# A change to a kernel

A Trainium2 kernel in Tile. Each change is traced through the code before it is run; then its result is given, and at the end why.

## The inputs

From the reference program:

~~~python
D_MODEL = 1024
BATCH = 1
SEQ = 128
DEPTH = 1
DEC_BATCH = 1
DEC_SEQ = 512
PAST_LEN = 256
GRID_W = 64
ML_HEADS = 4
ML_HEAD_DIM = D_MODEL // ML_HEADS
ML_WIDTH = ML_HEADS * ML_HEAD_DIM
DA_HEADS = 8
DA_HEAD_DIM = D_MODEL // (2 * DA_HEADS)
DA_V_DIM = 2 * DA_HEAD_DIM
DA_QK_WIDTH = 2 * DA_HEADS * DA_HEAD_DIM
DA_WIDTH = DA_HEADS * DA_V_DIM
D_FF = 2816
N_MOD = 9
N_GATE_COLS = 4 * ML_HEADS
CHUNK = 128
Q_BLOCK = 128
ROPE_BASE = 10000.0
EPS = 1e-6
IN_SIZES = (ML_WIDTH, ML_WIDTH, ML_WIDTH, ML_WIDTH, N_GATE_COLS,
            DA_QK_WIDTH, DA_QK_WIDTH, DA_WIDTH, D_MODEL, D_MODEL)
D_IN = 4 * ML_WIDTH + N_GATE_COLS + 2 * DA_QK_WIDTH + DA_WIDTH + 2 * D_MODEL
kernel_name = 'diffusion_hybrid_mlstm_diffattn_step'
~~~

The reference program's inputs, by name, type and shape:

~~~text
x_prompt: float32 [1, 128, 1024]
x_sample: float32 [1, 512, 1024]
c: float32 [1, 1024]
cache_k: float32 [1, 1, 256, 8, 2, 64]
cache_v: float32 [1, 1, 256, 8, 128]
state_C: float32 [1, 1, 2, 4, 256, 256]
state_n: float32 [1, 1, 2, 4, 256]
state_m: float32 [1, 1, 2, 4]
c_ctx: float32 [1024]
w_ada: float32 [1, 1024, 9216]
b_ada: float32 [1, 9216]
g_norm: float32 [1, 3, 1024]
ffn1_w1: float32 [1, 1024, 2816]
ffn1_w3: float32 [1, 1024, 2816]
ffn1_w2: float32 [1, 2816, 1024]
ffn2_w1: float32 [1, 1024, 2816]
ffn2_w3: float32 [1, 1024, 2816]
ffn2_w2: float32 [1, 2816, 1024]
w_in: float32 [1, 1024, 9232]
b_gate: float32 [1, 16]
g_qn: float32 [1, 64]
g_kn: float32 [1, 64]
lam_q1: float32 [1, 64]
lam_k1: float32 [1, 64]
lam_q2: float32 [1, 64]
lam_k2: float32 [1, 64]
g_sub: float32 [1, 128]
g_mh: float32 [1, 4, 256]
w_br_m: float32 [1, 1024, 1024]
w_br_d: float32 [1, 1024, 1024]
w_out: float32 [1, 1024, 1024]
~~~

## The kernel

This version passes the check below. Parts that the changes do not touch are left out, as marked.

~~~python
from contextlib import ExitStack, contextmanager
import concourse.bass as bass
import concourse.tile as tile
from concourse import mybir
from concourse._compat import with_exitstack
F32 = mybir.dt.float32
F32R = mybir.dt.float32r
BF16 = mybir.dt.bfloat16
AF = mybir.ActivationFunctionType
ALU = mybir.AluOpType
AX = mybir.AxisListType
PSUM = bass.MemoryType.PSUM
# ... lines 13 to 19 left out
KT = D // 128
# ... lines 21 to 26 left out
def tile_trunk(ctx: ExitStack, tc: tile.TileContext, a: dict):
# ... lines 28 to 68 left out
    rawp = ctx.enter_context(tc.tile_pool(name="raw", bufs=2))
    wp = ctx.enter_context(tc.tile_pool(name="wring", bufs=2))
# ... lines 71 to 73 left out
    def dma(out, in_):
        ins = nc.sync.dma_start(out=out, in_=in_)
        if in_order[0]:
            tc.keep_in_program_order(ins)
        return ins
    def load(pool, shape, src, **kw):
        t = pool.tile(shape, F32, **kw)
        dma(t, src)
        return t
    right = ExitStack()
    ntmp = right.enter_context(tc.tile_pool(name="ntmp", bufs=1, side="right"))
    def residual():
        stack = ExitStack()
        pool = stack.enter_context(tc.tile_pool(name="x1", bufs=1, side="right", reuse_waits="tile"))
# ... lines 88 to 108 left out
    def half(hf):
        return slice(hf * HALF, (hf + 1) * HALF)
    def load_raw(src):
        return load(rawp, [128, 2048], src, tag="raw", name="raw")
    def split_into(h, lo, src, raw=None):
        raw = load_raw(src) if raw is None else raw
# ... lines 115 to 117 left out
    def split_w(src, pool=None, tag="w", raw=None):
        p = pool or wp
        h = p.tile([128, 2048], F32R, tag=tag + "H", name="wH")
        lo = p.tile([128, 2048], F32R, tag=tag + "L", name="wL")
        return split_into(h, lo, src, raw)
    def mm3(ps, lh, ll, rh, rl, first, last):
        mm(ps, lh, rh, start=first, stop=False)
        mm(ps, lh, rl, start=False, stop=False)
        mm(ps, ll, rh, start=False, stop=last)
# ... lines 127 to 129 left out
        def tile(self, shape, dtype, tag, name):
            i = self.order.pop(0)
            self.order.append(i)
            return self.pool.tile(shape, dtype, tag=f"b{i}", name=name)
# ... lines 134 to 137 left out
    def rstd_of(pool, ss, inv_n, shape, tag, bufs=1, ytag=None, ybufs=1):
# ... lines 139 to 165 left out
            ps = psum.tile([128, 512], F32, tag="mm", name="ps_ss")
# ... lines 167 to 171 left out
            pool.tile([128, KT, T], F32R, tag="hH", name="hH"),
            pool.tile([128, KT, T], F32R, tag="hL", name="hL"),
# ... lines 174 to 190 left out
        return psum.tile([128, 512], F32, tag="mm", name="ps_f")[:, :HALF]
    class Granule:
        def __init__(self, nk, fetch):
            self.nk, self.fetch = nk, fetch
        def load(self):
            self.raw = rawp.tile([128, 2048], F32, tag="raw", name="raw")[:, : 512 * self.nk].rearrange("p (k n) -> p k n", n=256)
            self.loaded = self.fetch(self.raw)
            return self.loaded
        def two(self, pool, tag, n, bufs):
            return [pool.tile([128, n], F32R, tag=tag + c, name="w" + tag, bufs=bufs)[:, : n // 4 * self.nk] for c in "HL"]
        def parts(self, fp):
            nk, raw = self.nk, self.raw
            lo, hi = raw[:, :, 0:128], raw[:, :, 128:256]
# ... lines 204 to 245 left out
    class Winograd:
        begun = None
        def operand_sums(self, pair):
# ... lines 249 to 268 left out
            def low(i, r):
                kh, hf = places[i][0]
                ks = slice(2 * r, 2 * r + 2)
                next_of_vec(SS[i][:, 1, ks], a[r][kh][hf], SS[i][:, 0, ks].bitcast(F32), ALU.subtract)
# ... lines 273 to 277 left out
            def of(*todo):
# ... lines 279 to 290 left out
        def copy_of(self, p, tag, bufs=1, **kw):
# ... lines 292 to 434 left out
            def f(raw):
                n = b1 - b0
                for h in range(2):
                    ins = dma(raw[:, h * n : (h + 1) * n], self.w2[b0:b1, :, h, 256 * j : 256 * j + 256].rearrange("b p n -> p b n"))
                return ins.ins
# ... lines 440 to 630 left out
    class Columns:
        def __init__(self, n):
            self.todo, self.then, self.next, self.left = list(range(n)), {}, [], [8] * (n // 8)
        def place(self, n, csil, load, ahead=2):
            self.n, self.csil, self.load, self.ahead = n, csil, load, ahead
            self.fetch()
# ... lines 637 to 640 left out
        def tile(self, behind=None):
            self.n -= 1
            n, (raw, junk) = self.todo.pop(0), self.next.pop(0)
            ct = 16 + n
            with ExitStack() as st:
                if behind is not None:
                    st.enter_context(tc.issue_after(behind.ins))
                for v in range(2):
                    placed(vec.tensor_tensor_reduce(
                        out=junk, in0=raw, in1=self.csil[:, v, :], op0=ALU.mult, op1=ALU.add, scale=1.0, scalar=0.0,
                        accum_out=mod[:, ct, v : v + 1],
                    ))
            self.fetch()
            m = n // 8
            self.left[m] -= 1
            if self.left[m] == 0:
                j = slice(16 + 8 * m, 24 + 8 * m)
                tt(vec, mod[:, j, :], mod[:, j, :], b_ada[:, j, None].to_broadcast([128, 8, 2]), ALU.add)
                if m in self.then:
                    self.then[m]()
# ... lines 661 to 663 left out
    with ExitStack() as ph:
        fp = ph.enter_context(tc.tile_pool(name="ffn1", bufs=1))
        psum = Banks(ph.enter_context(tc.tile_pool(name="ps1", bufs=1, space=PSUM)))
# ... lines 667 to 674 left out
        class Opening:
# ... lines 676 to 678 left out
            def load(self, k):
                self.raw[k] = load(fp, [128, 2048], a["w_ada_k"][k], tag=("s1", "s2", "s4", "SO")[k % 4], name="raw_a")
            def bank(self, i, name):
                order, psum.order = psum.order, [i]
                t = psum.tile([128, 512], F32, tag="mm", name=name)
# ... lines 684 to 726 left out
                ps = psum.tile([128, 512], F32, tag="mm", name="ps_a")
# ... lines 728 to 740 left out
                ps = psum.tile([128, 512], F32, tag="mm", name="ps_at")
# ... lines 742 to 746 left out
            def norm(self, hf, d):
                c0 = hf * HALF
                h, lo = hs.hh(d, hf)
# ... lines 750 to 758 left out
        raws = [rawp.tile([128, 2048], F32, tag="raw", name="raw") for _ in range(2)]
# ... lines 760 to 771 left out
        def step(ps, k, hf, between=None):
            h, lo = hs.hh(k, hf)
# ... lines 774 to 790 left out
        psum.order = [4, 5, 6]
# ... lines 792 to 815 left out
        psum.order = [0, 1, 2, 3, 4, 5, 6, 7]
        first = acc()
        psum.order = [4, 5, 6]
# ... lines 819 to 857 left out
        psum.order = [4, 5, 6, 7, 0, 1, 2, 3]
# ... lines 859 to 876 left out
        def whole_units(w, gate, order):
            for f, hf in order:
                p = acc_tile(psum)
                for k in range(KT):
                    mm3(p, w.w(0, k, f), w.w(1, k, f), *hs.hh(k, hf), k == 0, k == KT - 1)
# ... lines 882 to 897 left out
        def load_columns(src):
            raw = ada_p[0].tile([128, D], F32, tag="raw", name="raw_a", bufs=2)
            nc.gpsimd.dma_start(out=raw, in_=src)
            return raw, ada_p[1]
        ada = ExitStack()
        ada_p = []
        def begin_columns():
            with tc.issue_after(hs.work[1][0].split_at):
                fourth()
            x_stack.close()
            pool = ada.enter_context(tc.tile_pool(name="ada", bufs=1, side="right", reuse_waits="tile"))
            csil = pool.tile([128, 2, D], F32, name="csil")
            dma(csil, a["c_rows"].partition_broadcast(128))
# ... lines 911 to 913 left out
            columns.place(11, csil, load_columns)
        box = {}
        places = []
        def add_pair(g):
            ps = slice(2 * g, 2 * g + 2)
# ... lines 919 to 922 left out
        def freed():
                t = hp.tile([128, 2, 2, 4, HALF], F32, tag="hL", name="ada").rearrange("p a b c n -> p (a b c n)")
                raws[:] = [t[:, :D], t[:, D : 2 * D]]
                junks[0] = t[:, 2 * D : 2 * D + D // 2].bitcast(BF16)
                columns.place(4, places[0], load_columns_down)
        def modulation(i, at):
            adds(i, at)
            if i < 20:
# ... lines 931 to 934 left out
                elif at and i == 18:
                    csil = fp.tile([128, 2, D], F32, tag="gB", name="csil")
                    places.append(csil)
                    dma(csil, csil_dram.partition_broadcast(128))
                    ada.close()
                    box["x"] = residual()
            elif at or 20 < i < 24 or i >= 28:
                if (i, at) == (20, 1):
# ... lines 943 to 946 left out
                    raws.insert(0, raws.pop())
                    junks[:] = [g[:, 2 * D :].bitcast(BF16)]
                    columns.place(9, places[0], load_columns_down, 4)
                for _ in range(TILES.get((i, at), 0)):
                    columns.tile(hs.at_vec)
        raws, junks = [], []
        def load_columns_down(src):
            raws.append(raws.pop(0))
            nc.gpsimd.dma_start(out=raws[0], in_=src)
# ... lines 956 to 960 left out
        def to_mixing(d, hf):
# ... lines 962 to 964 left out
            if d % 2:
                dma(x_dram[:, d - 1 : d + 1, half(hf)], box["x"][1][:, d - 1 : d + 1, half(hf)])
# ... lines 967 to 969 left out
        def norm2(psum, hf):
            rs = stats[hf].rstd(psum)
            xa, (hH, hL), shift = box["x"][1], hh2, m_of(3)
            for g in range(4):
                xs = xa[:, 2 * g : 2 * g + 2, half(hf)]
                tt(vec, xs, xs, rs[:, None, :].to_broadcast([128, 2, HALF]), ALU.mult)
                for d in (2 * g, 2 * g + 1):
                    for s0, s1, j in SEGS[hf]:
                        xd, sc, sh = xa[:, d, s0:s1], scale[:, 1, d, j : j + 1], shift[:, d, j : j + 1]
                        act(hH[:, d, s0:s1], xd, AF.Identity, scale=sc, bias=sh)
# ... lines 980 to 983 left out
                ins = tt(vec, hL[:, 2 * g : 2 * g + 2, half(hf)], xs, hH[:, 2 * g : 2 * g + 2, half(hf)].bitcast(F32), ALU.subtract)
# ... lines 985 to 991 left out
    hH, hL = hh2
    def tok_unit(psum, w, i, evac):
        wh, wl = w
        p = psum.tile([128, 512], F32, tag="mm", name="ps_t")
        p = p[:, :256]
        tok = slice(i * 128, (i + 1) * 128)
        for k in range(KT):
            mm3(p, hH[:, k, tok], hL[:, k, tok], wh[:, k * 256 : (k + 1) * 256], wl[:, k * 256 : (k + 1) * 256], k == 0, k == KT - 1)
        evac(p, i)
    def tok_group(psum, jobs, between):
        ps = [psum.tile([128, 512], F32, tag="mm", name="ps_t")[:, :256] for _ in jobs]
        for k in range(KT):
            for ((wh, wl), i, _), p in zip(jobs, ps):
                tok = slice(i * 128, (i + 1) * 128)
                mm3(p, hH[:, k, tok], hL[:, k, tok], wh[:, k * 256 : (k + 1) * 256], wl[:, k * 256 : (k + 1) * 256], k == 0, k == KT - 1)
            between(k)
        for (_, i, evac), p in zip(jobs, ps):
            evac(p, i)
    def feat_unit(psum, w, mt, hf, evac, z=None):
        cs = half(hf)
        p = psum.tile([128, 512], F32, tag="mm", name="ps_p")
# ... lines 1013 to 1015 left out
        evac(p, mt, hf)
    def feat_step(p, w, mt, cs, z, k):
        wh, wl = w
        zH, zL = z[k] if z else (hH[:, k], hL[:, k])
        col = k * 256 + mt * 128
        mm3(p, wh[:, col : col + 128], wl[:, col : col + 128], zH[:, cs], zL[:, cs], k == 0, k == KT - 1)
    class Fill:
        def __init__(self):
            self.q = []
# ... lines 1025 to 1037 stand in the diff
        def low(self):
            if self.lows:
                self.lows.pop(0)()
                return True
        def prefetch(self, i):
            self.high(i)
# ... lines 1044 to 1068 stand in the diff
            for _ in range(n):
                self.one()
        def pace(self, us, slots):
            self.due, self.rate = 0.0, us / slots
        def slot(self, least=1, weight=1.0):
            self.due += self.rate * weight
            while self.q and (least > 0 or self.due > 1.4):
                self.one()
                least -= 1
        def drain(self, keep=0):
            while len(self.q) > keep:
# ... lines 1080 to 1085 stand in the diff
        ]
    aT_dram = dp.tile([128, KT, T], F32, name="aT_dram")
    zT_dram = dp.tile([128, KT, T], F32, name="zT_dram")
    v_dram = dp.tile([4, 128, 5, 256], F32, name="v_dram")
    o_dram = dp.tile([128, KT, T], F32, name="o_dram")
    gm_dram = dp.tile([128, KT, T], F32, name="gm_dram")
# ... lines 1092 to 1097 left out
    mix = ctx.enter_context(ExitStack())
    gq_p = mix.enter_context(tc.tile_pool(name="mlgate", bufs=1))
    ident = load(gq_p, [128, 128], a["ident"], name="ident")
    identr = gq_p.tile([128, 128], F32R, name="identr")
    vec.tensor_copy(identr, ident)
    cols = gq_p.tile([128, 5, 4, 8], F32, name="cols")
    decay = gq_p.tile([128, 64, 5], F32, name="decay")
    att = ExitStack()
    qk = att.enter_context(tc.tile_pool(name="qk", bufs=1))
    psum = att.enter_context(tc.tile_pool(name="ps2", bufs=5, space=PSUM))
    ps_s = att.enter_context(tc.tile_pool(name="ps2s", bufs=1, space=PSUM))
    fill = Fill()
    def gate_products():
        raw = load(rawp, [128, KT, 128], a["w_g"], tag="raw", name="wg_raw")
        wgH = wide_p.tile([128, KT, 128], F32R, tag="BH", name="wgH", bufs=2)
        wgL = wide_p.tile([128, KT, 128], F32R, tag="BL", name="wgL", bufs=2)
        act(wgH, raw, AF.Copy)
        tt(vec, wgL, raw, wgH.bitcast(F32), ALU.subtract)
        ps = ps_s.tile([128, 1536], F32, tag="sc", name="ps_g")
        def step(hf, k):
            cs = half(hf)
            mm3(ps[:, 512 * hf : 512 * hf + HALF], wgH[:, k, :], wgL[:, k, :], hH[:, k, cs], hL[:, k, cs], k == 0, k == KT - 1)
        return ps, step
    def gate_rows(gt, ps):
# ... lines 1122 to 1126 left out
        for hf in range(2):
            cs = half(hf)
# ... lines 1129 to 1151 left out
        for d0, fl in ((0, False), (32, True)):
            r = slice(d0, d0 + 4)
# ... lines 1154 to 1160 left out
        for t, srcs in ((Ml, M), (bl, b)):
            vec.tensor_copy(t[0:32], srcs[0:32, 127::128])
            vec.tensor_copy(t[32:64], srcs[32:64, 0::128])
# ... lines 1164 to 1196 left out
    def gate_cols():
        j, Q = Q_at[0]
        for i0, n in ((0, 4), (4, 1)):
            p = psum.tile([128, 4, 128], F32, tag="mm", name="ps_c")
            for i in range(n):
                tr(p[:, i, :], Q[:, (i0 + i) * 128 : (i0 + i + 1) * 128], ident)
            vec.tensor_copy(
                cols[:, i0 : i0 + n, 2 * j : 2 * j + 2, :].rearrange("p i q (d h) -> p i (q d) h", d=2),
# ... lines 1205 to 1213 stand in the diff
        sq = rope_place("q")
        act(sq, raw, AF.Square)
        ss = rope_p[0].tile([128, 20], F32, tag="ss", name="ss", bufs=2)
        vec.tensor_reduce(out=ss, in_=sq.rearrange("p t (g d) -> p (t g) d", d=64), axis=AX.X, op=ALU.add)
        rs = rstd_of(rope_p[0], ss, 1.0 / 64, [128, 20], "qk")
# ... lines 1219 to 1234 left out
    def project_q(pr, now=lambda f: f()):
        def make():
            q_tok[pr] = t = (ap if pr % 2 else qk).tile([128, 5, 256], F32, tag="qtok", name="q_tok")
            def evac(p, i):
                act(t[:, i, :], p, AF.Copy)
                if i == 4:
                    now(lambda: qk_norm_rope(t, tabs[0]))
            return evac
        return a["w_dq"][pr], make
    def project_k(pr, now=lambda f: f()):
        def make():
            t = (ap if pr % 2 else qk).tile([128, 5, 256], F32, tag="ktok", name="k_tok")
            k_tok[pr] = t
            def evac(p, i):
                act(t[:, i, :], p, AF.Copy)
                def whole():
                    qk_norm_rope(t, tabs[1])
                    nc.sync.dma_start(out=a["new_k"][:, pr * 256 : (pr + 1) * 256], in_=t[:, 4, :])
                if i == 4:
                    now(whole)
            return evac
        return a["w_dk"][pr], make
    def project_v(pr):
        def make():
            v_tok[pr] = t = ap.tile([128, 7, 256], F32, tag="vtok", name="v_tok", bufs=2)
            nc.sync.dma_start(out=t[:, 4:6, :], in_=a["cache_v"][:, :, pr * 256 : (pr + 1) * 256])
            def evac(p, i):
                act(t[:, i if i < 4 else 6, :], p, AF.Copy)
                if i == 4:
                    nc.sync.dma_start(out=a["new_v"][:, pr * 256 : (pr + 1) * 256], in_=t[:, 6, :])
            return evac
        return a["w_dv"][pr], make
    class Head:
        def __init__(self, hd):
            self.hd = hd
            self.pr, self.h = divmod(hd, 2)
# ... lines 1271 to 1274 left out
        def pack_queries(self):
            hs = slice(self.h * 128, (self.h + 1) * 128)
            qv = q_tok[self.pr][:, :, hs].rearrange("p t (c d) -> p t c d", c=2)
# ... lines 1278 to 1280 left out
        def pack_keys(self):
            hs = slice(self.h * 128, (self.h + 1) * 128)
            kv = self.kv = k_tok[self.pr][:, :, hs].rearrange("p t (c d) -> p t c d", c=2)
# ... lines 1284 to 1286 left out
        def turn_features(self, pk, dst, key, ev):
            for i0, n in ((0, 2), (2, 2), (4, 1)):
                p = psum.tile([128, 2, 2, 128], F32R, tag="mm", name="ps_qkT")
# ... lines 1290 to 1293 left out
                o = 768 if key and i0 == 4 else i0 * 128
                ev(dst[:, :, o : o + n * 128].rearrange("p c (i t) -> p c i t", i=n), p[:, :, :n, :].bitcast(F32))
        def queries(self):
# ... lines 1297 to 1304 left out
            ck = load(ap, [128, 2, 256], a["cache_kd"][:, self.hd], tag="asq", name="ck")
# ... lines 1306 to 1312 left out
        def scores(self, qi):
            s = ps_s.tile([128, 1536], F32, tag="sc", name="sc")
            qs = slice(qi * 128, (qi + 1) * 128)
            qT, kH, kL = self.qT, self.kH, self.kL
            for c in range(2):
                if qi < 4:
# ... lines 1319 to 1326 left out
            if qi < 4:
# ... lines 1328 to 1332 left out
            self.s[qi] = sv, 768 if qi < 4 else 128, mn, sm, rc
        def soft(self, qi):
            sv, w, mn, sm, rc = self.s[qi]
            p0 = ap.tile([128, 768], F32, tag="p0", name="p0", bufs=2)
            p1 = ap.tile([128, 768], F32, tag="p1", name="p1")
            for c, p in enumerate((p0, p1)):
                self.exp = act(p[:, :w], sv[:, c, :], AF.Exp, bias=mn[:, c : c + 1], scale=-1.0, accum_out=sm[:, c : c + 1])
            self.s[qi] = p0, p1, w, sm, rc
        def mix(self, qi):
            p0, p1, w, sm, rc = self.s[qi]
# ... lines 1343 to 1346 left out
            self.s[qi] = (p0, rc)
        def turn(self, qi):
            p0, rc = self.s[qi]
            nk = 6 if qi < 4 else 1
# ... lines 1351 to 1353 left out
                p = psum.tile([128, 4, 128], F32, tag="mm", name="ps_wT")
# ... lines 1355 to 1357 left out
            self.s[qi] = (wT, rc)
        def values(self, qi):
            wT, rc = self.s.pop(qi)
            nk = 6 if qi < 4 else 1
            p = psum.tile([128, 512], F32, tag="mm", name="ps_o")
            p = p[:, :128]
            for k in range(nk):
                kk = k if qi < 4 else 6
                mm(p, wT[:, k, :], v_tok[self.pr][:, kk, self.h * 128 : (self.h + 1) * 128], start=k == 0, stop=k == nk - 1)
            ts(self.ao[:, qi, :], p, rc[:, 0:1], ALU.mult)
# ... lines 1368 to 1375 left out
        def finish(self):
            aT = ap.tile([128, T], F32, tag="asq", name="aT")
            for i0, n in ((0, 4), (4, 1)):
                p = psum.tile([128, 4, 128], F32, tag="mm", name="ps_aT")
# ... lines 1380 to 1382 left out
            nc.sync.dma_start(out=aT_dram[:, self.hd, :], in_=aT)
    def gate_evac(dst, g, pool):
        def f(p, mt, hf):
            t = pool().tile([128, HALF], F32, tag="stage", name="stage", bufs=2)
            act(t, p, AF.Copy)
# ... lines 1388 to 1396 stand in the diff
    def pairs(tag, name):
        return [pair(tag, i, name) for i in range(4)]
    def load_columns_raw(src):
        t = rawp.tile([128, 2048], F32, tag="raw", name="raw_a")
        dma(t[:, :D], src)
        return t[:, :D], t[:, D : D + D // 2].bitcast(BF16)
    mqT, mkT = {}, {}
    def load_queries(h):
        mqT[h] = pair("q", h, "mqT")
        nc.sync.dma_start(out=mqT[h], in_=mq_dram[:, 2 * h : 2 * h + 2, :])
    def load_keys(h):
        mkT[h] = pair("k", h, "mkT")
        nc.sync.dma_start(out=mkT[h], in_=mk_dram[:, 2 * h : 2 * h + 2, :])
    def v_evac(h):
        def f(p, i):
            t = ap.tile([128, HALF], F32, tag="stage", name="stage", bufs=2)
            act(t[:, 0:256], p, AF.Copy)
            nc.sync.dma_start(out=v_dram[h][:, i, :], in_=t[:, 0:256])
        return f
    def feature(src, evac):
        fill.granule(src, lambda: feat_units(psum, evac()))
    def token(project):
        src, make = project
# ... lines 1420 to 1437 stand in the diff
        def __init__(self, kh, hf):
            self.k0, self.cs = 4 * kh, half(hf)
        def __getitem__(self, at):
            return (hH, hL)[at[1]][:, self.k0 + at[2], self.cs]
    class Gates(Winograd):
        at_sigmoid = None
        def __init__(self, fp, tmp, psum):
# ... lines 1445 to 1447 left out
            qk = [(a[n], dst, h, f) for h in range(4) for n, dst, f in (("w_mq", mq_dram, self.query), ("w_mk", mk_dram, self.plain))]
            o = [(a["w_mo"], o_dram, h, self.opening) for h in range(4)]
            self.work = []
            for src, dst, g, f in gate[:5] + qk[:3] + o[:1] + qk[3:5] + o[1:2] + qk[5:7] + o[2:3] + qk[7:] + o[3:] + gate[5:]:
                gr = Granule(4, lambda raw, src=src[g]: dma(raw, src))
                if f == self.query:
                    gr.scaled = dict(scale=0.0625)
                self.work.append([gr, lambda i: self.ops[i], self.done(dst, g, f), lambda i: None])
        def place_of_fourth(self):
            return self.fp.tile([128, 2, 4, HALF], F32R, tag="s6", name="S")
        def plain(self, t, p, u):
            if u is None:
# ... lines 1460 to 1462 left out
        def query(self, t, p, u):
            if u is None:
# ... lines 1465 to 1467 left out
        def opening(self, t, p, u):
            if self.at_sigmoid is None:
                with tc.issue_after(at_rope[0].ins):
                    tc.keep_in_program_order(nc.scalar.preload_act_table_set("sigmoid_and_others"))
            if u is not None:
# ... lines 1473 to 1475 left out
        def done(self, dst, g, out):
            def f(mt, hf, p, u):
                t = self.tmp.tile([128, HALF], F32, tag=("nsq", "nt")[mt], name="g_out", bufs=2)
                out(t, p, u)
                nc.sync.dma_start(out=dst[:, 2 * g + mt, half(hf)], in_=t)
            return f
    ropes, tabs, nlam, gs, rope_p = [], [], [None], [None], [None]
    wide = ExitStack()
    wide_p = wide.enter_context(tc.tile_pool(name="wide", bufs=1))
    G = Gates(wide_p, ntmp, psum)
    (src_q, e_q), (src_k, e_k) = project_q(0, ropes.append), project_k(0, ropes.append)
# ... lines 1487 to 1498 left out
    heads = [Head(hd) for hd in range(8)]
    gates = ExitStack()
    tok_group(psum, [(w_q, i, e_q) for i in (2, 3, 4)], lambda k: None)
# ... lines 1502 to 1506 left out
    x_stack.close()
    tok_group(psum, [(w_k, i, e_k) for i in (2, 3, 4)], lambda k: None)
# ... lines 1509 to 1512 left out
    def tables():
        tab0 = rope_p[0].tile([128, 4, 4, 64], F32, tag="pk", name="tab0", bufs=2)
        cosT, sinT, lamv = tab0[:, 0], tab0[:, 1], tab0[:, 2]
        g_q, g_k = (load(qk, [128, 64], a[n].partition_broadcast(128), name=n) for n in ("g_qn", "g_kn"))
# ... lines 1517 to 1520 left out
        gs[0] = load(qk, [128, 1], a["g_sub"], name="gs")
        ts(gs[0], gs[0], 1.0 - LAM_INIT, ALU.mult)
        ldot = qk.tile([128, 2], F32, name="ldot")
# ... lines 1524 to 1528 left out
        lexp = qk.tile([128, 2], F32, name="lexp")
        act(lexp, ldot, AF.Exp)
        nlam[0] = qk.tile([128, 1], F32, name="nlam")
        stt(nlam[0], lexp[:, 1:2], -LAM_INIT, lexp[:, 0:1], ALU.add, ALU.subtract)
        for nm, g in (("q", g_q), ("k", g_k)):
            A = qk.tile([128, 4, 64], F32, name="ropeA" + nm)
            B = qk.tile([128, 4, 64], F32, name="ropeB" + nm)
# ... lines 1536 to 1539 left out
            tabs.append((A, B, g))
    early = ExitStack()
    rope_p[0] = early.enter_context(tc.tile_pool(name="early", bufs=1, side="right", reuse_waits="tile"))
    def between(i, at):
# ... lines 1544 to 1546 left out
        elif (i, at) == (4, 1):
            early.close()
            pool = ada.enter_context(tc.tile_pool(name="adag", bufs=1, side="right", reuse_waits="tile"))
# ... lines 1550 to 1552 left out
            columns.place(len(IN_GATES), csil, load_columns)
        elif (i, at) == (len(G.work) - 2, 0):
            fill.q[0][3] = load_raw(fill.q[0][0])
        elif (i, at) == (len(G.work) - 1, 1):
            natural_log_exp()
            fill.prefetch(0)
        if (i, at) in IN_GATES:
            columns.tile(G.at_vec)
    IN_GATES = [(i, 1) for i in range(5, 17)]
    ada = ExitStack()
    G.products(G.work, between, narrow=2)
    wide.close()
    ada.close()
    right.close()
    ap = att.enter_context(tc.tile_pool(name="att", bufs=1, reuse_waits="tile"))
    rope_p[0] = ap
    gt = gates.enter_context(tc.tile_pool(name="gates", bufs=1))
    heads[0].pack()
    fill.units(3)
    heads[0].queries()
    fill.units(2)
    heads[0].keys(0)
    fill.units(2)
# ... lines 1576 to 1579 left out
    fill.units(2)
    fill.eager = False
    ROWS = {(0, 0): 1, (1, 0): 1, (1, 1): 1, (2, 0): 2}
    def aside(hd, qi, part):
        if hd == 0:
            for _ in range(ROWS.get((qi, part), 0)):
                next(rows, None)
        if part == 0:
            with written():
                fill.low()
        if part == 1 and hd == 1 and qi in (1, 2):
            gate_load(qi - 1)
        if part == 0 and hd == 1 and qi in (2, 3):
            gate_cols()
    one = (1, 0)
    UNITS = {hd: (one,) * 5 + ((1, 1, 1),) for hd in range(7)}
    UNITS[5] = UNITS[6] = (one,) * 5 + ((1, 1, 0),)
    UNITS[7] = (one,) * 4 + ((0, 0), (0, 0))
    late = None
    for hd in range(8):
        H = heads[hd]
        for qi in range(5):
            n = UNITS[hd][qi]
            with written():
                H.scores(qi)
                if qi > 0:
                    H.turn(qi - 1)
                H.soft(qi)
            aside(hd, qi, 0)
            fill.units(n[0])
            with written():
                H.mix(qi)
            if late is not None:
                late()
                late = None
            if qi > 0:
                with written():
                    H.values(qi - 1)
            if qi == 3 and hd < 7:
                with written():
                    heads[hd + 1].pack()
# ... lines 1621 to 1628 stand in the diff
        n = UNITS[hd][-1]
        with written():
            H.turn(4)
        if hd < 7:
            N = heads[hd + 1]
            N.queries()
            fill.units(n[0])
# ... lines 1636 to 1639 left out
            fill.units(n[1])
            N.keys(1)
            with written():
                fill.ahead()
            fill.units(n[2])
            late = H.finish
        else:
            fill.eager = True
            fill.units(1)
            H.values(4)
            H.finish_norm()
            fill.drain(2)
# ... lines 1652 to 1658 stand in the diff
    ada_p = ada.enter_context(tc.tile_pool(name="ada2", bufs=1, side="right"))
    mp = ml.enter_context(tc.tile_pool(name="ml", bufs=1, reuse_waits="tile"))
    psum = ml.enter_context(tc.tile_pool(name="ps3", bufs=8, space=PSUM, reuse_waits="tile"))
    mask = load(mp, [128, 2, 128], a["mask"], name="mask")
    fill.pace(0.6, 1)
    class Memory:
# ... lines 1665 to 1667 left out
        def load(self, fetch=nc.sync.dma_start):
            h = self.h
            self.P = mp.tile([128, 5, 2, 128], F32, tag="P", name="P", bufs=2)
            self.va = mp.tile([128, 5, 258], F32, tag="va", name="va", bufs=2)
            for d in range(2):
                fetch(
                    out=self.P[:, :, d, :], in_=nm_dram[32 * d + h].partition_broadcast(128).rearrange("p (c t) -> p c t", c=5)
                )
            fetch(out=self.va[:, :, 0:256], in_=v_dram[h])
            vec.memset(self.va[:, :, 256:257], 1.0)
            vec.memset(self.va[:, :, 257:258], 0.0)
            with ExitStack() as st:
              if h == 1:
                st.enter_context(tc.issue_after(mem[0].at_P.ins))
              for d in range(2):
                tt(vec, self.P[:, :, d, :], self.P[:, :, d, :], mask[:, d, None, :].to_broadcast([128, 5, 128]), ALU.add)
            self.ktok = mp.tile([128, 5, 256], F32, tag="ktok", name="mktok", bufs=2)
            self.hs = mp.tile([128, 5, 256], F32, tag="hs", name="hs", bufs=2)
        def load_c(self):
            self.C = [load(mp, [128, 2, 258], a["c_aug"][d, self.h], tag=f"C{d}", name="C", bufs=2) for d in range(2)]
        def prep(self, i):
            h = self.h
            q, k = mqT[h], mkT[h]
            tok = slice(i * 128, (i + 1) * 128)
            p = psum.tile([128, 512], F32, tag="mm", name="ps_k")
            for dt in range(2):
                tr(p[:, dt * 128 : (dt + 1) * 128], k[:, dt, tok], ident)
            act(self.ktok[:, i, :], p[:, 0:256], AF.Copy)
            p = psum.tile([128, 512], F32, tag="mm", name="ps_st")
            p = p[:, :128]
            for dt in range(2):
                mm(p, k[:, dt, tok], q[:, dt, tok], start=dt == 0, stop=dt == 1)
# ... lines 1700 to 1702 left out
        def cell(self, i, d, accumulate, inter, update):
            h = self.h
            hd = 4 * d + h
            va, hs, C = self.va, self.hs, self.C[d]
            p1 = psum.tile([128, 512], F32, tag="mm", name="ps_n1")
            p1 = p1[:, :258]
            mm(p1, self.P[:, i, d, :], va[:, i, :], start=True, stop=True)
            tok = slice(i * 128, (i + 1) * 128)
            num = p1
            if inter:
                p2 = psum.tile([128, 512], F32, tag="mm", name="ps_n2")
                p2 = p2[:, :258]
                for dt in range(2):
                    mm(p2, mqT[h][:, dt, tok], C[:, dt, :], start=dt == 0, stop=dt == 1)
                num = mp.tile([128, 258], F32, tag="num", name="num", bufs=3)
                self.nums.append(act(num, p2, AF.Copy, scale=cols[:, i, 2, hd : hd + 1]))
                tt(vec, num, p1, num, ALU.add)
            if update:
                wv_ = mp.tile([128, 258], F32, tag="wv", name="wv", bufs=2)
                act(wv_, va[:, i, :], AF.Copy, scale=cols[:, i, 1, hd : hd + 1])
# ... lines 1723 to 1727 left out
                    p3 = psum.tile([128, 512], F32, tag="mm", name="ps_u")
# ... lines 1729 to 1739 left out
            ts(den, num[:, 256:257], cols[:, i, 3, hd : hd + 1], ALU.max)
# ... lines 1741 to 1756 left out
        def finish(self, i):
            hs, so = self.hs, self.so
            stt(hs[:, i, :], hs[:, i, :], self.rs[:, i : i + 1], self.g, ALU.mult, ALU.mult)
            p = psum.tile([128, 512], F32, tag="mm", name="ps_hT")
            for dt in range(2):
                tr(p[:, dt * 128 : (dt + 1) * 128], hs[:, i, dt * 128 : (dt + 1) * 128], ident)
            tok = slice(i * 128, (i + 1) * 128)
            tt(vec, so[:, :, tok], p[:, 0:256].rearrange("p (a b) -> p a b", a=2), so[:, :, tok], ALU.mult)
            if self.h == 3:
                for dt in range(2):
                    z = zHL[6 + dt]
                    act(z[0][:, tok], so[:, dt, tok], AF.Copy)
                    tt(vec, z[1][:, tok], so[:, dt, tok], z[0][:, tok].bitcast(F32), ALU.subtract)
            elif i == 4:
                nc.sync.dma_start(out=zT_dram[:, 2 * self.h : 2 * self.h + 2, :], in_=so)
    def split_part(src, dst):
        act(dst[:, 0], src, AF.Copy)
        tt(vec, dst[:, 1], src, dst[:, 0].bitcast(F32), ALU.subtract)
        return dst[:, 0], dst[:, 1]
    aHL = []
    def attended():
        k = len(aHL)
        if k % 3 == 0:
            attended.raw = load(rawp, [128, min(3, KT - k), T], aT_dram[:, k : min(k + 3, KT), :], tag="raw", name="a_raw")
        if k < 4:
            t = in_pools["k"].tile([128, 2, T], F32R, tag=f"k{k}", name="aHL")
# ... lines 1783 to 1785 left out
        aHL.append(split_part(attended.raw[:, k % 3], t))
    mem = [Memory(h) for h in range(4)]
    in_order[0] = True
    mem[0].load(dma)
    mem[0].load_c()
    csil2 = ada_p.tile([128, 2, D], F32, name="csil")
# ... lines 1792 to 1797 stand in the diff
    for i in range(5):
        mem[0].prep(i)
        fill.slot(0, 0.5)
    for h in range(4):
        m = mem[h]
        later = [[] for _ in range(10)]
        if h < 3:
            mem[h + 1].load()
            for i in range(5):
                later[3 + i].append(lambda i=i: mem[h + 1].prep(i))
        if h > 0:
            for i in range(5):
                later[4 + i].append(lambda i=i: mem[h - 1].finish(i))
        if h == 3:
            for k in range(KT):
                later[2 + k].append(attended)
        later[9].append(m.gate)
        steps = [(s, 0, s >= 2, True, s < 3) if d == 0 else (3 - s, 1, s >= 2, True, s < 3) for s in range(4) for d in range(2)]
        steps += [(4, d, d == 1, False, True) for d in range(2)]
        for n, (st, then) in enumerate(zip(steps, later)):
# ... lines 1818 to 1822 left out
            fill.slot(0)
        m.stats()
    fill.drain()
# ... lines 1826 to 1829 left out
    def gate_of(src, g, mt, hf, **kw):
        if (mt, hf) == (0, 0):
            sig[0] = kw.pop("pool").tile([128, 2, T], F32, name="sig", **kw)
            nc.sync.dma_start(out=sig[0], in_=src[:, 2 * g : 2 * g + 2, :])
            act(sig[0], sig[0], AF.Sigmoid)
        return sig[0][:, mt, half(hf)]
    def d_evac(g):
        def f(p, mt, hf):
            t = gate_of(gd_dram, g, mt, hf, pool=mp, tag=("ktok", "P", "va", "hs")[g], bufs=2)
            ml_vec[0] = tt(vec, y1[g][:, mt, half(hf)], p, t, ALU.mult)
        return f
    ml_vec = [None]
    for g in range(4):
        fill.granule(a["w_brd"][g], feat_units(psum, d_evac(g), aHL))
    for i in range(5):
        with ExitStack() as st:
            if i == 0:
                st.enter_context(tc.issue_after(mem[3].nums[-2].ins))
            fill.one()
        mem[3].finish(i)
    for k in range(6):
        if k % 3 == 0:
            raw = load(rawp, [128, 3, T], zT_dram[:, k : k + 3, :], tag="raw", name="z_raw")
# ... lines 1853 to 1855 left out
    def load_columns_so(src):
        turn.append(turn.pop(0))
        t = mp.tile([128, 2, T], F32, tag=turn[0], name="raw_a", bufs=1 + (turn[0] == "ktok")).rearrange("p a t -> p (a t)")[:, :D]
        nc.gpsimd.dma_start(out=t, in_=src)
        return t, junk
    junk = mp.tile([128, 2, 258], F32, tag="N", name="junk", bufs=1).rearrange("p a n -> p (a n)")[:, : D // 2].bitcast(BF16)
    columns.place(5, csil2, load_columns_so, 2)
    for k in range(11):
        fill.one()
        if k % 2 == 0 and columns.n:
            columns.tile(ml_vec[0])
    ml.close()
    mix.close()
    psum = Banks(ctx.enter_context(tc.tile_pool(name="ps4", bufs=1, space=PSUM, reuse_waits="tile")))
    tmp = ctx.enter_context(tc.tile_pool(name="tmp", bufs=1))
    out = ExitStack()
    zp = out.enter_context(tc.tile_pool(name="yy", bufs=1))
    x_pairs = [pair("k", i, "x") for i in range(2)]
    with tc.tile_pool(name="gate", bufs=1, reuse_waits="tile") as gp:
        junk = gp.tile([128, D], BF16, name="junk")
        turn = [2, 3]
        def load_columns_pair(src):
            turn.append(turn.pop(0))
            raw = pair("k", turn[0], "raw_a").rearrange("p a t -> p (a t)")[:, :D]
            nc.gpsimd.dma_start(out=raw, in_=src)
            return raw, junk
        columns.place(7, csil2, load_columns_pair, 2)
        yH, yL = hh_tiles(zp)
        yHL = [(yH[:, k], yL[:, k]) for k in range(KT)]
        def m_evac(g):
            def f(p, mt, hf):
                cs = half(hf)
                t = gp.tile([128, HALF], F32, tag="ym", name="ym", bufs=3)
                tt(vec, t, p, gate_of(gm_dram, g, mt, hf, pool=gp, tag="sig", bufs=2), ALU.mult)
                ml_vec[0] = tt(vec, t, t, y1[g][:, mt, cs], ALU.add)
                d = 2 * g + mt
                act(yH[:, d, cs], t, AF.Copy)
                tt(vec, yL[:, d, cs], t, yH[:, d, cs].bitcast(F32), ALU.subtract)
            return f
        for g in range(4):
            fill.granule(a["w_brm"][g], feat_units(psum, m_evac(g), zHL))
        for g in range(2):
            nc.sync.dma_start(out=x_pairs[g], in_=x_dram[:, 2 * g : 2 * g + 2, :])
        fill.units(2)
        while fill.q:
            fill.units(2)
            if columns.n:
                columns.tile(ml_vec[0])
                if not columns.n:
                    x_pairs += [pair("k", i, "x") for i in range(2, 4)]
                    for g in range(2, 4):
                        nc.sync.dma_start(out=x_pairs[g], in_=x_dram[:, 2 * g : 2 * g + 2, :])
    ada.close()
    x = [x_pairs[d // 2][:, d % 2, :] for d in range(KT)]
    fp = out.enter_context(tc.tile_pool(name="out", bufs=1))
    class Halves:
        def __init__(self, lo, hi):
            self.t = (lo, hi)
# ... lines 1914 to 1918 left out
    W.append(split_w(a["w_out"][2], fp, "w2"))
    raw = load_raw(a["w_out"][3])
    t = [in_pools["q"].tile([128, 1024], F32R, tag=f"q{i}", name="wo") for i in range(4)]
# ... lines 1922 to 1925 left out
    W.append((Halves(t[0], t[1]), Halves(t[2], t[3])))
# ... lines 1927 to 1930 left out
    def out_units(hf):
        def evac(p, mt, hf):
            d = 2 * g + mt
            add_residual(x, p, d, hf, m5)
            nc.sync.dma_start(out=x2_dram[:, d, half(hf)], in_=x[d][:, half(hf)])
            st[hf].add(d)
        for g in range(4):
            for mt in range(2):
                feat_unit(psum, W[g], mt, hf, evac, yHL)
# ... lines 1940 to 1965 left out
    hs.fp = ctx.enter_context(tc.tile_pool(name="ffn2", bufs=1, reuse_waits="tile"))
# ... lines 1967 to 1988 left out
        raw = pair("k", 2, "raw_a").rearrange("p a t -> p (a t)")[:, :D]
# ... lines 1990 to 2017 left out
def lay_out(inputs):
# ... lines 2019 to 2047 left out
    at = 0
# ... lines 2049 to 2085 left out
    tok = np.arange(512)
# ... lines 2087 to 2125 left out
~~~

## The check

Each version is built for the chip and then run in the instruction-level simulator with its race detector on. The run must end, and the outputs must be finite and agree with the reference within bounds. A version can fail by a data race, a semaphore race, a deadlock, NaN or inf, wrong values, a read of memory that it has not written, or a refusal by the build. The simulator fills memory that was never written with NaN and refuses most reads of bytes that still belong to an earlier tile. Tile gives a tile its slot at its first write; tiles of one tag take their slots in the order in which the code first writes them, while other ready work may be reordered; a deadlock over slots is found when the kernel is built. The race detector takes semaphore waits and drains, with what follows from them, as order. Queue order serves between TensorE's matmuls and transposes, except in the row-tile case below; on another engine it does not order a compute instruction's write after an earlier compute instruction's read, whatever the distance. It also counts as data races, when nothing orders them, two engines on one PSUM bank and 32-partition quadrant, reads included; two matmuls from different row tiles of one tiling mode into one bank and quadrant; and two Pool instructions in which different Q7 cores both read or both write the same 16 partitions, the cores being counted from each operand's start partition. A wait on an engine's compute instruction covers its earlier compute instructions. Most reads of SBUF or PSUM bytes last written under another tensor's name are refused, padding included.

## Change 1, to the kernel above

~~~diff
--- before.py
+++ after.py
@@ -1025,13 +1025,31 @@
             self.due = self.rate = 0.0
             self.eager = True
             self.lows = []
+            self.spare, self.since = None, 0
         def granule(self, src, units):
             self.q.append([src, units, None, None])
+        def pair(self, srcs, units):
+            for half in range(2):
+                self.q.append([(srcs, half), units if half else None, None, None])
+        def load(self, src):
+            if not isinstance(src, tuple):
+                return load_raw(src)
+            raw = rawp.tile([128, 2048], F32, tag="raw", name="raw")
+            srcs, h = src
+            for g in range(2):
+                dma(raw.rearrange("p (k n) -> p k n", n=512)[:, :, 256 * g : 256 * g + 256], srcs[g][:, 4 * h : 4 * h + 4, :])
+            return raw
+        def place(self, i):
+            self.since += 1
+            if self.spare is not None and self.since > 2 and i + 2 < len(self.q):
+                self.since = 0
+                return [self.spare.tile([128, 2048], F32R, tag="x" + t, name="w" + t) for t in "HL"]
+            return [wp.tile([128, 2048], F32R, tag="w" + t, name="w" + t) for t in "HL"]
         def high(self, i):
             if i < len(self.q) and self.q[i][2] is None:
                 g = self.q[i]
-                raw = load_raw(g[0]) if g[3] is None else g[3]
-                g[2] = h, lo = [wp.tile([128, 2048], F32R, tag="w" + t, name="w" + t) for t in "HL"]
+                raw = self.load(g[0]) if g[3] is None else g[3]
+                g[2] = h, lo = self.place(i)
                 act(h, raw, AF.Copy)
                 self.lows.append(lambda: tt(vec, lo, raw, h.bitcast(F32), ALU.subtract))
                 return True
@@ -1044,25 +1062,35 @@
             while i == 0 and self.low():
                 pass
         def ahead(self):
-            for i in range(2):
+            n = 2 + (self.spare is not None) + (len(self.q) > 1 and self.q[0][1] is None and callable(self.q[1][1]) is False and len(self.q[1][1]) == 1)
+            for i in range(n):
                 if self.high(i):
                     break
-            if len(self.q) > 2 and self.q[2][3] is None:
-                self.q[2][3] = load_raw(self.q[2][0])
+            if sum(g[2] is None and g[3] is not None for g in self.q) < 2:
+                for g in self.q[: n + 2]:
+                    if g[2] is None and g[3] is None:
+                        g[3] = self.load(g[0])
+                        break
         def one(self):
             if not self.q:
                 return
-            g = self.q[0]
+            first = self.q[0]
+            wide = first[1] is None
+            g = self.q[1] if wide else first
+            if callable(g[1]):
+                g[1] = g[1]()
             self.prefetch(0)
+            if wide and len(g[1]) % 2:
+                self.high(1)
+                while self.low():
+                    pass
             if self.eager:
                 self.prefetch(1)
                 self.low()
-            if callable(g[1]):
-                g[1] = g[1]()
             cost, f = g[1].pop(0)
-            f(g[2])
+            f((first[2], g[2]) if wide else g[2])
             if not g[1]:
-                self.q.pop(0)
+                del self.q[: 1 + wide]
             self.due -= cost
             return cost
         def units(self, n):
@@ -1080,6 +1108,21 @@
                 self.one()
     def tok_units(psum, evac):
         return [(2.6, lambda w, i=i: tok_unit(psum, w, i, evac)) for i in range(5)]
+    def wide_units(psum, evacs):
+        at = [None]
+        def half_unit(ws, i, h):
+            if h == 0:
+                at[0] = psum.tile([128, 512], F32, tag="mm", name="ps_t")
+            p = at[0]
+            tok = slice(i * 128, (i + 1) * 128)
+            wh, wl = ws[h]
+            for k in range(4):
+                c, kk = slice(512 * k, 512 * k + 512), 4 * h + k
+                mm3(p, hH[:, kk, tok], hL[:, kk, tok], wh[:, c], wl[:, c], kk == 0, kk == KT - 1)
+            if h:
+                for j, evac in enumerate(evacs):
+                    evac(p[:, 256 * j : 256 * j + 256], i)
+        return [(2.8, lambda ws, i=i, h=h: half_unit(ws, i, h)) for i in range(5) for h in range(2)]
     def feat_units(psum, evac, z=None):
         return [
             (3.3, lambda w, mt=mt, hf=hf: feat_unit(psum, w, mt, hf, evac, z)) for mt in range(2) for hf in range(2)
@@ -1205,9 +1248,9 @@
                 p[:, :n].rearrange("p i (b c) -> p i b c", c=32)[:, :, :, 0:4],
             )
     def rope_place(of):
-        if not in_pools:
+        if not late_p:
             return rope_p[0].tile([128, 5, 256], F32, tag="pk", name="rope", bufs=2)
-        return pair("k", "qk".index(of), "rope").rearrange("p a b -> p (a b)").rearrange("p (t n) -> p t n", t=5)
+        return late_p[0].tile([128, 5, 256], F32, tag="rope", name="rope")
     at_rope = [None]
     def qk_norm_rope(raw, tab):
         A, B, g = tab
@@ -1388,9 +1431,11 @@
             nc.sync.dma_start(out=dst[:, 2 * g + mt, half(hf)], in_=t)
         return f
     in_pools = {}
+    late_p = []
     def begin_pools():
         gates.close()
-        in_pools["k"] = ctx.enter_context(tc.tile_pool(name="mlk", bufs=1, side="right"))
+        late_p.append(att.enter_context(tc.tile_pool(name="late", bufs=1, reuse_waits="tile")))
+        fill.spare = late_p[0]
     queries_of = ExitStack()
     def pair(tag, i, name):
         return in_pools[tag].tile([128, 2, T], F32, tag=f"{tag}{i}", name=name)
@@ -1420,18 +1465,24 @@
         fill.granule(src, lambda: tok_units(psum, make()))
     def values_of(h):
         token((a["w_mv"][h], lambda: v_evac(h)))
+    def wide(*projects):
+        fill.pair([src for src, _ in projects], lambda: wide_units(psum, [make() for _, make in projects]))
     def projections(pr):
-        token(project_k(pr))
-        token(project_q(pr))
+        wide(project_k(pr), project_q(pr))
+    def memory_values(h):
+        return a["w_mv"][h], lambda: v_evac(h)
     def gate_unit(src, dst, g, pool):
         feature(src[g], lambda: gate_evac(dst, g, pool))
     attention, memory = (lambda: ap), (lambda: mp)
     token(project_v(0))
-    for pr in range(1, 4):
-        projections(pr)
-        token(project_v(pr))
-    for h in range(4):
-        values_of(h)
+    projections(1)
+    token(project_v(1))
+    projections(2)
+    token(project_v(2))
+    projections(3)
+    wide(project_v(3), memory_values(0))
+    wide(memory_values(1), memory_values(2))
+    values_of(3)
     gate_unit(a["w_gm"], gm_dram, 3, memory)
     gate_unit(a["w_gd"], gd_dram, 3, memory)
     class Of:
@@ -1621,8 +1672,6 @@
             aside(hd, qi, 1)
             if (hd, qi) == (0, 2):
                 begin_pools()
-            elif hd == 6 and qi < 4:
-                load_keys(qi)
             fill.units(n[1])
             with written():
                 fill.ahead()
@@ -1652,7 +1701,10 @@
             with written():
                 H.finish()
     att.close()
+    fill.spare = None
+    in_pools["k"] = ctx.enter_context(tc.tile_pool(name="mlk", bufs=1, side="right", reuse_waits="tile"))
     in_pools["q"] = queries_of.enter_context(tc.tile_pool(name="mlq", bufs=1, side="right", reuse_waits="tile"))
+    load_keys(0)
     load_queries(0)
     ml = ExitStack()
     ada = ExitStack()
@@ -1792,6 +1844,7 @@
     dma(csil2, csil_dram.partition_broadcast(128))
     in_order[0] = False
     for h in range(1, 4):
+        load_keys(h)
         load_queries(h)
     with written():
         fill.units(3)
~~~

### Trace

1. The hunks in order.
 - `Fill` gains `spare`, `since`, `pair`, `load` and `place`. A weight granule can now go to tags `xH`/`xL` of a spare pool as well as `wH`/`wL` of `wp` (`bufs=2`).
 - `ahead` looks at `n` granules instead of 2; `one` drives two queue entries as one wide job.
 - `wide_units`: 10 half units, each two (h=0 and h=1) on one `[128, 512]` PSUM tile of tag `mm`.
 - `rope_place`: one tag `rope` in the new pool `late`, instead of the `k0`/`k1` pairs.
 - `begin_pools` opens `late` on the left and no longer `mlk`; `mlk` opens after `att.close()`.
 - The queue becomes v0, (k1,q1), v1, (k2,q2), v2, (k3,q3), (v3,mv0), (mv1,mv2), mv3, gm, gd.
 - `load_keys` moves from head 6 to after `att.close()`.

2. Shapes. A packed half raw is `[128, 2048]`, viewed as `(k n)` with n=512, so k=4. Each source fills columns `256*g` to `256*g+255` from its k rows `4*h:4*h+4`, and the two DMAs cover all 2048 columns. `half_unit` reads `slice(512 * k, 512 * k + 512)` for k 0..3, which ends at 2048. `kk = 4*h+k` runs 0..7, with start at 0 and stop at 7. The output is 512 fp32, exactly one 2 KiB bank, within the limit that the Trainium skill's page "PSUM — Partial Sum Buffer" sets. The evacuations take columns 0..255 and 256..511. These operands close.

3. Does another group's start clear the open half sum? Between h=0 and h=1, other units write other `mm` tiles. Each PSUM tile is padded to its own bank, so a start there clears bits in another bank. The open tile keeps one of 5 slots and four remain. That closes for values.

4. Is the second half written before it is read? `one` sets `wide = first[1] is None`, runs `prefetch(0)`, then for an odd remaining length runs `self.high(1)` and drains the lows. The list has length 10 before h=0 and 9 before h=1, so the second granule is forced before its first use. `prefetch(0)` drains the lows for the first granule. Closed.

5. Unit counts: 5+10+5+10+5+10+10+10+5+4+4 = 78, as before (5+45+20+8). Printed units before head 0: 3+2+2+2 = 9. Lines 1576 to 1579 are left out and might add some. Heads 0 to 4 take 8 each, heads 5 and 6 take 7, and head 7 takes one at each of qi 0 to 3. Pair 1 ends at unit 15, pair 2 at 30, pair 3 at 45, and v3 at 55. Head 2's keys are packed at unit 9+8+4=21, head 4's at 37, head 6's at 53; head 6 begins after unit 56. Producers precede consumers in the code.

6. Rope: `sq` comes from `late_p[0]` with one buffer. Lines 1219 to 1234, where a second `rope_place` could stand, are left out, so that cannot be settled. Space: `late` is 8192+8192+5120 = 21504 bytes against 4*5120 = 20480 for `mlk`, a growth of 1024 during attention; the total cannot be formed.

7. Keys: `load_keys(0)` comes after `in_pools["k"]` is opened and before `mem[0].prep`, which reads `mkT[0]`; the others load with the queries. `mk_dram` was written in the gate phase. Closed.

8. Which slot does each granule take? `place` takes the spare when `self.since > 2 and i + 2 < len(self.q)`. The first three calls have `spare` None: v0 (since 1), p1a (2), p1b (3), all in w. `begin_pools` at (0, 2) sets the spare. By hand:
 - v1: since 4, x, reset. p2a: 1, w. p2b: 2, w.
 - v2: 3, x. p3a w, p3b w.
 - va (first half of v3,mv0): 3, x. vb: 1, w. m1a: 2, w.
 - m1b: 3, index 3 of 7, 5 < 7, x.
 - mv3: since 1, w. gm: since 2, w. gd: since 3, but the length test fails, w.

9. Does `ahead` ever ask for a slot whose holder is still needed by later units? With the spare, n = 3, and 4 when one half unit of a pair is left.
 - Queue [p1a, p1b, v1, ...]: index 2 is v1 in x, empty. At one left, p2a takes p1a's slot, and the h=0 units have all been issued.
 - Queue [v1, p2a, p2b, ...]: p2b takes p1b's slot, finished.
 - Queue [p3a, p3b, va, vb]: va takes v2's x slot, finished; vb takes p3a's at one left.
 - Queue [va, vb, m1a, m1b]: m1a takes p3b's; at one left m1b takes va's x slot, whose h=0 uses are issued.
 - Queue [m1a, m1b, mv3, gm, gd]: mv3 takes vb's w slot, finished; at one left gm takes m1a's.
 All close up to here.

10. The tail: queue [mv3, gm, gd]. The wide jobs end at unit 65. With 9 units before head 0, head 6 ends at 63, and head 7 makes 64 at qi 0 and 65 at qi 1. At qi 0 one half unit is left, n=4 and gm is placed. At qi 1, `ahead` has n = 2+1 = 3: index 0 and 1 are placed, so `self.high(2)` acts on gd. `i + 2 < len(self.q)` is 4 < 3, false, so it goes to `wp`. Both w slots hold mv3 (none of its 5 units issued) and gm. gd's first write `act(h, raw, AF.Copy)` must await the release of mv3, after unit 70. A few hidden units only move this to an earlier call. The old `range(2)` never reached index 2.

11. Can that Copy simply be delayed? The call is inside `with written():`. The body of `written` is left out; its use with `keep_in_program_order` in this file points to holding those instructions in code order. At qi 2, `H.soft(2)` is also in `written()`, so its Exp on ScalarE would stand behind the gd Copy. At qi 3 `H.turn(2)` transposes the result of that Exp into an `mm` tile, and unit 67, one of mv3's, opens its own `mm` tile after it. Tiles of one tag are first written in code order, so unit 67 waits for `turn(2)`, which waits for the Exp, which waits for the gd Copy, which waits for unit 70 after 67. This is a cycle. The x pair stands free meanwhile, but the length test keeps gd out of it.

12. Remaining: `att.close()` comes after `drain(2)`, which leaves gm and gd, both in `wp`; no spare tile is read after the close. Stage tiles keep two buffers. No further fault appears.

13. Ranking: the tail cycle of steps 10 and 11 comes first, found over slots at build time. It rests on `written` holding ScalarE order, which is not printed. The rope temporaries and the 1 KiB growth are only open points. The forecast is a deadlock.

Verdict before the run: it deadlocks (chance of passing: 29 in 100).

### Result

The version deadlocked.

~~~text
DeadlockException: Deadlock detected!
Tile wH_10882 (needed by I-10884, InstActivation from kernel.py::44) is waiting for a slot of tag 'wH' (without tag= or offset=, a tile's tag is its name) of pool 'wring' (bufs=2); all of that tag's slots are held by wH_10384, wH_10820.
Tile a_raw_12523 (needed by I-12524, InstDMACopy from kernel.py::75) is waiting for a slot of tag 'raw' of pool 'raw' (bufs=2); all of that tag's slots are held by a_raw_12408, raw_10387.
Tile aHL_12410 (needed by I-12411, InstActivation from kernel.py::44) is waiting for a slot of tag 'k0' of pool 'mlk' (bufs=1); all of that tag's slots are held by mkT_11185.
Tile aHL_12463 (needed by I-12464, InstActivation from kernel.py::44) is waiting for a slot of tag 'k1' of pool 'mlk' (bufs=1); all of that tag's slots are held by mkT_11217.
Tile aHL_12493 (needed by I-12494, InstActivation from kernel.py::44) is waiting for a slot of tag 'k2' of pool 'mlk' (bufs=1); all of that tag's slots are held by mkT_11221.
If the tiles on a line above must be live at the same time, raise bufs= for their tag or give some of them another tag.
  line 2176, in kernel: build(nc, {k: v.shape for k, v in o.items()})
  line 2161, in build: with tile.TileContext(nc, schedule_with_timeline_sim=True) as tc:
~~~

## Trying a fix

Steps 10 and 11 found it. By code order, `wH_10384` is likely mv3, `wH_10820` gm and `wH_10882` gd, whose loaded `raw_10387` stays held. The `mlk` waits follow. `ahead` must leave gd unplaced while mv3 holds a slot; the spare closes before gd is used.

~~~diff
--- before.py
+++ after.py
@@ -1063,5 +1063,5 @@
                 pass
         def ahead(self):
-            n = 2 + (self.spare is not None) + (len(self.q) > 1 and self.q[0][1] is None and callable(self.q[1][1]) is False and len(self.q[1][1]) == 1)
+            n = 2 + (self.spare is not None and len(self.q) > 3) + (len(self.q) > 1 and self.q[0][1] is None and callable(self.q[1][1]) is False and len(self.q[1][1]) == 1)
             for i in range(n):
                 if self.high(i):
~~~

With [mv3, gm, gd] queued, `n` is 2, so gd keeps only its raw tile and is placed after mv3 leaves, through `prefetch(1)` or `prefetch(0)` following `drain(2)`. Longer queues keep their lookahead, so gm still follows m1a. No space is added. The build may still have hidden a race or a refused read around `late`, `rope` or the reopened `mlk`, since the simulator had not run yet. Chance of passing: 77 in 100.

The patched version passed the check.

The pass confirms that the deadlock came from placing gd while mv3 and gm held both slots. It does not show the granule names in the message, nor the two left-out legs: `written` and lines 1576 to 1579. The patched version was not run on a chip. The patch cures the fault, and gives up placing gd early during mv3's units; gd's raw tile is still loaded ahead. `place` still counts calls and takes no account of live tiles, so with a reordered queue an early first write could again wait behind two live tiles of `wp`.

## Why change 1 failed

The rule comes from the message and the check: a tile gets its slot at its first write, and a cycle of waits over slots is refused when the kernel is built. `place` chooses a pool by a count of calls and by the queue's length, not by which tiles are live, so it cannot hold back a first write that has no free slot. In the kernel before the change, `ahead` with `for i in range(2):` prepared at most two granules for two slots.

On a chip. The build stops while the instructions are being ordered, so no program exists and nothing reaches a chip.

The trace in hindsight. Step 10 decided the case, and it holds. So do the 78 units, the 63 after head 6 with 9 before head 0, and mv3's span from 66 to 70.

Step 11's way back from the Copy to mv3's units rests on the unprinted body of `written`; the message lists slot waits only, so that leg stays likely. Step 10's exact calls depend on left-out lines before head 0. The pass of the patched version leaves the rope temporaries and the 1 KiB growth of step 6 without a fault in this check, though the left-out lines still do not show why.

To carry over. When a prefetch window over a ring of slots is widened, find for each early first write, the tail of the queue included, which live tiles hold the slots it will get. A wait for a slot is harmless by itself; it deadlocks when the holder's last use in turn has to wait for that write, through data, slots or a kept program order. Where it does, narrow the window, choose the pool by live tiles, or break the order that closes the cycle.
